# A change to a kernel

A Trainium2 kernel in Tile. Each change is traced through the code before it is run; then its result is given, and at the end why.

## The inputs

From the reference program:

~~~python
D_MODEL = 1024
BATCH = 1
SEQ = 2048
DEPTH = 1
DEC_BATCH = 8
DEC_SEQ = 1
PAST_LEN = 16384
PAGE_SIZE = 128
EPS = 1e-6
D_LRU = D_MODEL
LRU_BLOCKS = 8
LRU_BW = D_LRU // LRU_BLOCKS
LRU_C = 8.0
CONV_W = 4
GLA_HEADS = 4
GLA_DV = D_MODEL // GLA_HEADS
GLA_DK = GLA_DV // 2
GLA_RANK = 16
GLA_TAU = 16.0
GLA_CHUNK = 64
D_GLA = GLA_HEADS * GLA_DV
D_MIX = D_LRU + D_GLA
IN_SIZES = (D_LRU, D_LRU, GLA_HEADS * GLA_DK, GLA_HEADS * GLA_DK, D_GLA, GLA_RANK, D_GLA)
D_IN = sum(IN_SIZES)
SPLITS = [int(s) for s in np.cumsum(IN_SIZES)[:-1]]
kernel_name = "hymba_rglru_gla_adaln_step"
_drawn_inputs = setup_inputs
def setup_inputs(seed: int = 0) -> dict:
    key = jax.random.key(seed)
    ks = jax.random.split(key, 24)
    nrm = lambda k, s, sc: jax.random.normal(k, s, jnp.float32) * sc
    u = jax.random.uniform(ks[14], (DEPTH, D_LRU), jnp.float32, 0.9, 0.999)
    s = u ** (1.0 / LRU_C)
    lru_lambda = jnp.log(s) - jnp.log1p(-s)
    return {
        "x_prompt": nrm(ks[0], (BATCH, SEQ, D_MODEL), 1.0),
        "x_sample": nrm(ks[1], (DEC_BATCH, DEC_SEQ, D_MODEL), 1.0),
        "state_lru_h": nrm(ks[2], (DEPTH, DEC_BATCH, D_LRU), 0.5),
        "state_lru_conv": nrm(ks[3], (DEPTH, DEC_BATCH, CONV_W - 1, D_LRU), 1.0),
        "state_gla": nrm(ks[4], (DEPTH, DEC_BATCH, GLA_HEADS, GLA_DK, GLA_DV), 1.0),
        "c_prompt": nrm(ks[5], (BATCH, D_MODEL), 1.0),
        "c_sample": nrm(ks[6], (DEC_BATCH, D_MODEL), 1.0),
        "g_norm": 1.0 + nrm(ks[7], (DEPTH, D_MODEL), 0.02),
        "w_ada": nrm(ks[8], (DEPTH, D_MODEL, 3 * D_MODEL), 0.5 * D_MODEL ** -0.5),
        "b_ada": nrm(ks[9], (DEPTH, 3 * D_MODEL), 0.02),
        "w_in": nrm(ks[10], (DEPTH, D_MODEL, D_IN), D_MODEL ** -0.5),
        "conv_w": nrm(ks[11], (DEPTH, CONV_W, D_LRU), CONV_W ** -0.5),
        "conv_b": nrm(ks[12], (DEPTH, D_LRU), 0.02),
        "w_gate_x": nrm(ks[13], (DEPTH, LRU_BLOCKS, LRU_BW, LRU_BW), LRU_BW ** -0.5),
        "b_gate_x": nrm(ks[15], (DEPTH, D_LRU), 0.02),
        "w_gate_a": nrm(ks[16], (DEPTH, LRU_BLOCKS, LRU_BW, LRU_BW), LRU_BW ** -0.5),
        "b_gate_a": nrm(ks[17], (DEPTH, D_LRU), 0.02),
        "lru_lambda": lru_lambda,
        "w_gla_g2": nrm(ks[18], (DEPTH, GLA_RANK, GLA_HEADS * GLA_DK), GLA_RANK ** -0.5),
        "b_gla_g2": nrm(ks[19], (DEPTH, GLA_HEADS * GLA_DK), 0.02),
        "g_gla_norm": 1.0 + nrm(ks[20], (DEPTH, GLA_HEADS, GLA_DV), 0.02),
        "w_out": nrm(ks[21], (DEPTH, D_MIX, D_MODEL), D_MIX ** -0.5),
        "g_final": 1.0 + nrm(ks[22], (D_MODEL,), 0.02),
    }
def setup_inputs(seed=0):
    import zlib
    import numpy as np
    out = dict(_drawn_inputs(seed))
    spreads = {}
    factors = {'b_gate_x': 8.0, 'b_gate_a': 8.0, 'b_gla_g2': 5.926, 'g_gla_norm': 8.0, 'g_final': 2.796}
    for name, (base, spread) in spreads.items():
        noise = np.random.default_rng([zlib.crc32(name.encode()), seed]).standard_normal(out[name].shape)
        drawn = base * np.exp(spread * noise) if base else spread * noise
        out[name] = __import__('jax').numpy.asarray(drawn.astype(out[name].dtype))
    for name, factor in factors.items():
        out[name] = (out[name] * factor).astype(out[name].dtype)
    return out
~~~

## The kernel

This version passes the check below. Parts that the changes do not touch are left out, as marked.

~~~python
# ... lines 1 to 5 stand in the diff
from concourse._compat import with_exitstack
F32 = mybir.dt.float32
F32R = mybir.dt.float32r
I32 = mybir.dt.int32
AF = mybir.ActivationFunctionType
OP = mybir.AluOpType
P = 128
D = 1024
KT = D // P
T = 2048
TH = T // 2
NS = 8
H = 4
DK = 128
DV = 256
# ... lines 21 to 28 stand in the diff
SEGS = (((0, 512), (512, 512)), ((0, 384), (384, 384), (768, 264)))
HEADS = (3, 0, 1, 2)
LRU_TILES = ((0,), (1, 2), (3, 4), (5, 6, 7))
def dram(ap, off, pattern):
    return bass.AP(tensor=ap.tensor, offset=ap.offset + off, ap=pattern)
@with_exitstack
def hybrid_kernel(ctx, tc, i, o):
    nc = tc.nc
    V, S, G, PE, SP = nc.vector, nc.scalar, nc.gpsimd, nc.tensor, nc.sync
    const = ctx.enter_context(tc.tile_pool(name="const", bufs=1))
    dpool = ctx.enter_context(tc.tile_pool(name="dpool", bufs=1, space=bass.MemoryType.DRAM))
    psum = ctx.enter_context(tc.tile_pool(name="psum", bufs=1, space=bass.MemoryType.PSUM))
    def acc():
        return psum.tile([P, 512], F32, tag="acc", name="acc", bufs=4)
    def tps():
        return psum.tile([P, 512], F32, tag="tp", name="tp", bufs=2)
# ... lines 45 to 47 left out
    ident = const.tile([P, P], F32, name="ident")
    p1 = ExitStack()
    cp = p1.enter_context(tc.tile_pool(name="cp", bufs=1))
    hnp = p1.enter_context(tc.tile_pool(name="hnp", bufs=1))
    wp = p1.enter_context(tc.tile_pool(name="wp", bufs=2))
    xp = p1.enter_context(tc.tile_pool(name="xp", bufs=2))
    xp.tile([P, PAD_XP], F32, name="pad", bufs=1)
    jp = xp.tile([P, 512], I32, tag="f512", name="jp")[:, :P]
    G.iota(jp, pattern=[[1, P]], base=0, channel_multiplier=-1)
    V.tensor_scalar(ident, jp, 0.0, None, op0=OP.is_equal)
# ... lines 58 to 72 left out
    vecT = cp.tile([P, KT, NROW], F32, name="vecT")
    sc = cp.tile([P, KT, 32], F32, tag="sc", name="sc")
    V.memset(sc, 0.0)
    Gm = cp.tile([P, KT, 9], F32, name="Gm")
    Sh = cp.tile([P, KT, 9], F32, name="Sh")
    gsc = cp.tile([P, KT], F32, name="gsc")
    hbx = cp.tile([P, KT], F32, name="hbx")
    hba = cp.tile([P, KT], F32, name="hba")
    lc2 = cp.tile([P, KT], F32, name="lc2")
    lc4 = cp.tile([P, KT], F32, name="lc4")
    St = [cp.tile([P, DV], F32, name=f"S{h}") for h in range(H)]
# ... lines 84 to 89 stand in the diff
        x = pool.tile([P, 16], F32, tag="rs_x", name="rs_x", bufs=1)[:rows, :n]
        V.tensor_scalar(x, ss, scale, EPS, op0=OP.mult, op1=OP.add)
        V.tensor_scalar(t.bitcast(I32), x.bitcast(I32), 1, None, op0=OP.logical_shift_right)
        V.tensor_scalar(y.bitcast(I32), t.bitcast(I32), -1, 0x5F3759DF, op0=OP.mult, op1=OP.add)
        for it in range(3):
            V.tensor_tensor(t, y, y, op=OP.mult)
            V.scalar_tensor_tensor(t, t, -0.5, x, op0=OP.mult, op1=OP.mult)
            V.scalar_tensor_tensor(out if it == 2 else y, t, 1.5, y, op0=OP.add, op1=OP.mult)
    gls = hnp.tile([48, TH + NS], F32R, name="gls")
    hnp.tile([P, PAD], F32, name="pad")
    hh = hnp.tile([P, KT, TH + 64], F32R, name="hh")
    hl = hnp.tile([P, KT, TH + 64], F32R, name="hl")
# ... lines 102 to 116 stand in the diff
            pt = tps().rearrange("p (k t) -> p k t", k=2)
            f = xp.tile([P, 2, 256], F32, tag="f512", name="hnf")
            for kt in range(2):
                for j in range(2):
                    PE.transpose(pt[:, kt, j * P:(j + 1) * P],
                                 xt[j][:, (k2 + kt) * P:(k2 + kt + 1) * P], ident)
            S.activation(f[:, 0], pt[:, 0], AF.Identity, scale=Gm[:, k2, 8:9], bias=Sh[:, k2, 8:9])
# ... lines 124 to 129 stand in the diff
            q = 2 * g + j
            if q in (0, 1, 7):
                x = xp.tile([P, TH + NS], F32, tag="xt", name="xt")[:, :D]
            elif q == 2:
                x = gp.tile([P, D], F32, tag="on", name="xo")
            else:
                x = gp.tile([P, D], F32, tag="vh" if q < 5 else "vl", name="xv", bufs=2)
            t0 = TH + q * P
            SP.dma_start(x, i["x_prompt"][0, t0:t0 + P])
            xt.append(x)
        normalize(xp, xt)
        return xt
    fs = cp.tile([P, KT, NS], F32, name="fs")
    def modulate_samples(pool, xn):
        pt = tps()[:, :64].rearrange("p (k b) -> p k b", b=NS)
        for kt in range(KT):
            PE.transpose(pt[:, kt], xn[:NS, kt * P:(kt + 1) * P], ident[:NS, :NS])
        V.tensor_tensor(fs, pt, Gm[:, :, :NS], op=OP.mult)
        V.tensor_tensor(fs, fs, Sh[:, :, :NS], op=OP.add)
    def hn_sample():
        c = slice(TH, TH + NS)
# ... lines 151 to 174 stand in the diff
    def value_mm(ps, c, w, n, kts):
        for kt in range(*kts):
            hi, lo, _ = w[kt // 4]
            PE.matmul(ps, hh[:, kt, c], hi[:, kt % 4], start=kt == 0, stop=False)
# ... lines 179 to 272 stand in the diff
        la = st.tile([P, KT], F32, name="la")
        lb = st.tile([P, KT], F32, name="lb")
        S.activation(la, vecT[:, :, R_LAM], AF.Abs)
        S.activation(la, la, AF.Exp, scale=-1.0)
        S.activation(la, la, AF.Ln, bias=1.0)
        V.tensor_scalar(lb, vecT[:, :, R_LAM], 0.0, None, op0=OP.min)
# ... lines 279 to 284 stand in the diff
        V.tensor_scalar(ml[:, 1:2], jc, -2.0 * RANK, None, op0=OP.is_gt)
        V.tensor_tensor(ml[:, 0:1], ml[:, 0:1], ml[:, 1:2], op=OP.mult)
        V.tensor_scalar(ml[:, 1:2], ml[:, 0:1], -1.0, 1.0, op0=OP.mult, op1=OP.add)
        V.tensor_copy(g2h, g2r)
# ... lines 289 to 309 stand in the diff
            a, b = hh[:, kt, c0:c0 + n], hl[:, kt, c0:c0 + n]
# ... lines 311 to 317 stand in the diff
        (G if half == 1 and ct in LRU_TILES[3][1:] else S).dma_start(
            mixd[t0:t0 + npr // P, :, ct].rearrange("t p c -> p t c"),
            y[:, :npr].rearrange("p (t c) -> p t c", c=P))
        if npr < n:
            V.tensor_copy(mixs[:, ct, :NS], y[:, npr:n])
    pend = []
    clock = [0, 0]
    def after(units, fn, gla=False):
        clock[1] += 1
        heapq.heappush(pend, (clock[0] + units, clock[1], fn, gla))
    def tick(units=1.0):
# ... lines 329 to 335 left out
        while any(e[3] for e in pend):
# ... lines 337 to 340 left out
    def ada_gate():
        pg = acc()
        def step(kt):
            w = xp.tile([P, TH + NS], F32, tag="xt", name="xt")[:, :D]
            SP.dma_start(w, i["w_ada"][0, kt * P:(kt + 1) * P, 2 * D:])
            def mm():
                for g in range(4):
                    PE.matmul(pg[32 * g:32 * g + 32, :256], sc[:, kt], w[:, g * 256:(g + 1) * 256],
                              start=kt == 0, stop=kt == KT - 1)
                if kt + 2 < KT:
                    step(kt + 2)
                if kt == KT - 1:
                    gr = xp.tile([P, 512], F32, tag="f512", name="gr")[:, :256]
                    S.copy(gr, pg[:, :256])
                    SP.dma_start(gated, gr)
# ... lines 356 to 373 stand in the diff
        vs = gp.tile([P, DV], F32, tag="os", name="vs")
        ps = acc()
        for kt in range(KT):
            raw = w[kt // 4][2]
            for g in range(4):
                PE.matmul(ps[32 * g:32 * g + NS, :n4], fs[:, kt], raw[:, kt % 4, g * n4:(g + 1) * n4],
                          start=kt == 0, stop=kt == KT - 1)
        for g in range(4):
            r = slice(32 * g, 32 * g + NS)
            (S.copy if g % 2 else V.tensor_copy)(vs[r, :min(n4, DV - g * n4)], ps[r, :min(n4, DV - g * n4)])
        for g in range(4):
            c = slice(g * n4, min((g + 1) * n4, DV))
# ... lines 386 to 411 stand in the diff
        ps = acc()
        PE.matmul(ps[:, :n], g2s[:, h * DK:(h + 1) * DK], gls[:, c0:c0 + n], start=True, stop=True)
        ps = ps[:, :n]
        b2 = vecT[:, h, R_BG2:R_BG2 + 1]
        xb = gp.tile([P, 512], F32, tag="xb", name="xb", bufs=3)[:, :n]
        e = gp.tile([P, 512], F32, tag="e", name="e", bufs=2)[:, :n]
        S.activation(e, ps, AF.Abs, bias=b2)
        V.tensor_scalar(xb, ps, b2, 0.0, op0=OP.add, op1=OP.min)
        S.activation(e, e, AF.Exp, scale=-1.0)
# ... lines 421 to 431 stand in the diff
            S.activation(smp[:, 2], b[:, npr:n], AF.Exp, scale=1.0 / 16)
        b3 = b[:, :npr].rearrange("p (c t) -> p c t", t=P)
        for c in range(nch):
            V.tensor_tensor_scan(b3[:, c], b3[:, c], b3[:, c], 0.0, op0=OP.add, op1=OP.bypass)
        f = gp.tile([P, 8], F32, tag="f", name="f", bufs=3)
        V.tensor_copy(f[:, 0:1], b3[:, 0, 63:64])
        V.tensor_tensor(f[:, 1:1 + nch], b3[:, :, 127], b3[:, :, 63], op=OP.subtract)
        if nch > 1:
            V.tensor_tensor(f[:, 1:nch], f[:, 1:nch], b3[:, 1:, 63], op=OP.add)
        mid = gp.tile([P, 4], F32, tag="mid", name="mid")
        V.tensor_copy(mid[:, :nch], b3[:, :, 63])
        S.activation(f[:, :1 + nch], f[:, :1 + nch], AF.Exp, scale=1.0 / 16)
        V.tensor_tensor(b3, b3, mid[:, :nch, None].to_broadcast([P, nch, P]), op=OP.subtract)
        e2 = gp.tile([P, 512], F32, tag="e", name="e", bufs=2)
# ... lines 446 to 461 stand in the diff
        return e1, e2, f, smp
    def gla_start(half, h, s, prep):
        qi, ki, f, _ = prep
        c0, n = SEGS[half][s]
        nch = min(n, TH - c0) // P
        first = half == 0 and s == 0
        pa = tps()
        pk = tps()
        for c in range(nch):
            t = slice(c * P, (c + 1) * P)
# ... lines 472 to 479 left out
        kT = [xp.tile([P, 512], F32R, tag="f512", name="kTh"), gp.tile([P, 512], F32R, tag="kTl", name="kTl")]
        S.copy(kT[0][:, :nch * P], pk[:, :nch * P])
        V.tensor_tensor(kT[1][:, :nch * P], pk[:, :nch * P], kT[0][:, :nch * P].bitcast(F32), op=OP.subtract)
        on = gp.tile([P, 4, DV], F32, tag="on", name="on")
        ss = gp.tile([P, 4], F32, tag="oss", name="oss")
# ... lines 485 to 487 left out
    def gla_chunk(half, h, s, c, prep, run, v):
        qi, _, f, _ = prep
        kT, on, ss = run
        first = half == 0 and s == 0 and c == 0
        t = slice(c * P, (c + 1) * P)
        pkv = psum.tile([P, 512], F32, tag="kv", name="pkv", bufs=1)[:, :DV]
        tt = SEGS[half][s][0] // P + c
        vh, vl = [x[tt // 4][:, tt % 4] for x in v]
# ... lines 496 to 498 left out
        po = psum.tile([P, 512], F32, tag="o", name="po", bufs=1)[:, :DV]
# ... lines 500 to 510 left out
    def gla_norm(nch, run):
        _, on, ss = run
        rs = gp.tile([P, 4], F32, tag="ors", name="ors")
# ... lines 514 to 516 left out
    def sample_state(h, smp, b0, st):
        if b0 == 0:
            st[:] = [cp.tile([P, NS, 32], F32, tag="sc", name="qm"), gp.tile([P, DV], F32, tag="os", name="os")]
            V.memset(st[0], 0.0)
        qm, os_ = st
        po = psum.tile([P, 512], F32, tag="o", name="po", bufs=1)[:, :DV]
        vb = xp.tile([P, 4, DV], F32, tag="xt", name="xt")
        SP.dma_start(vb, dram(vsd, (h * NS + b0) * DV, [[0, P], [DV, 4], [1, DV]]))
        s0 = xp.tile([P, 4, DV], F32, tag="xt", name="xt")
# ... lines 526 to 537 left out
        V.tensor_tensor(os_, os_, po, op=OP.add)
        ss = gp.tile([P, 4], F32, tag="oss2", name="oss2")
        rs = gp.tile([P, 4], F32, tag="ors2", name="ors2")
# ... lines 541 to 544 left out
        ps = project(w, c0, n)
        z = lp.tile([P, 512], F32, tag="zs", name="zs", bufs=4)[:, :n]
        S.activation(z, ps, AF.Tanh, scale=0.5)
        V.scalar_tensor_tensor(z, z, 1.0, ps, op0=OP.add, op1=OP.mult)
        return z
    def gla_out(half, h, s, on, os_, zs):
        c0, n = SEGS[half][s]
        nch = min(n, TH - c0) // P
        for dt in range(2):
            pt = tps()
            for c in range(nch):
                PE.transpose(pt[:, c * P:(c + 1) * P], on[:, c, dt * P:(dt + 1) * P], ident)
            if os_ is not None:
                PE.matmul(pt[:, nch * P:n], os_[:, dt * P:(dt + 1) * P], sel4, start=True, stop=True)
            ct = 2 * h + dt
            z = zs[dt]
            V.scalar_tensor_tensor(z, pt[:, :n], gsc[:, ct:ct + 1], z, op0=OP.mult, op1=OP.mult)
# ... lines 562 to 570 stand in the diff
            if c == 0:
                prep[s, "run"] = gla_start(half, h, s, prep[s])
                after(1.5 if half else 1, lambda: chunks(s, 1), True)
                return
            gla_chunk(half, h, s, c - 1, prep[s], prep[s, "run"], v)
            if c < nch:
                after(1, lambda: chunks(s, c + 1), True)
                return
            gla_norm(nch, prep[s, "run"])
            after(2.5 if half else 1 if s + 1 < ns else 2, lambda: finish(s), True)
            if s + 1 < ns:
                after(0, lambda: chunks(s + 1, 0), True)
            elif half == 1:
                SP.dma_start(o[4][0, 0, h], St[h])
        def finish(s):
            if (s, 1) not in zs or (s == 2 and os_[0] is None):
                after(1, lambda: finish(s), True)
                return
            gla_out(half, h, s, prep[s, "run"][1], os_[0] if s == 2 else None, [zs[s, 0], zs[s, 1]])
        def sample(smp, b0):
# ... lines 591 to 607 stand in the diff
            for dt in range(2):
                zs[s, dt] = silu2(wz[dt], c0, n)
                tick()
    def lru_units(half, last_a=None):
        n = TH + half * NS
        n_ = slice(0, n)
        pr = slice(0, TH)
        sm = slice(TH, TH + NS)
        def t_(tag, dt=F32, extra=0):
            return lp.tile([P, TH + NS + extra], dt, tag=tag, name=tag)
        def conv(j, s, xa, cv, xh, xl):
            c0, sn = SEGS[half][s]
# ... lines 620 to 668 left out
        def out(j, s, h, z):
# ... lines 670 to 672 left out
            c0, sn = SEGS[half][s]
# ... lines 674 to 677 left out
        def xa_load(j):
# ... lines 679 to 686 left out
            raw = lp.tile([P, 2, P], F32, tag="wgr", name="wgr")
# ... lines 688 to 691 left out
            parts[j] = dpool.tile([P, 2, 2, P], F32, tag=f"wg{j}", name="parts")
            SP.dma_start(parts[j], wg.bitcast(F32))
            return t
        def xa_unit(t, s):
# ... lines 696 to 702 left out
            c0, sn = SEGS[half][s]
# ... lines 704 to 711 left out
        def za_unit(t, s):
            c0, sn = SEGS[half][s]
# ... lines 714 to 717 left out
    def lru(half, js):
        xa_load, xa_unit, za_load, za_unit = lru_units(half)
        ss = range(len(SEGS[half]))
# ... lines 721 to 727 left out
    def lru_last_a(js):
        xa_load, xa_unit, za_load, za_unit = lru_units(0)
        xt = [hn_load(0)]
# ... lines 731 to 756 left out
    mp = ctx.enter_context(tc.tile_pool(name="mp", bufs=1, side="right", reuse_waits="tile"))
# ... lines 758 to 770 left out
    def load_mix(tt, pool, raw, pieces=((0, 8), (8, KM))):
# ... lines 772 to 785 left out
        return mp.tile([P, D], F32, tag="raw", name="mr", bufs=2).rearrange("p (k t) -> p k t", t=P)
# ... lines 787 to 789 left out
        raws[k] = pool.tile([P, D], F32, tag=tag, name="raw", bufs=bufs)
# ... lines 791 to 794 left out
        V.tensor_tensor(wol[k], raws[k], woh[k].bitcast(F32), op=OP.subtract)
# ... lines 796 to 808 left out
    xa_load, xa_unit, za_load, za_unit = lru_units(
        1, lambda: xp.tile([P, TH + NS], F32, tag="xt", name="xt"))
# ... lines 811 to 821 left out
    wo = ctx.enter_context(tc.tile_pool(name="wo", bufs=1, reuse_waits="tile"))
# ... lines 823 to 843 left out
        V.tensor_tensor(gbc, gbc, bgt, op=OP.add)
# ... lines 845 to 855 left out
    class Out:
        def __init__(self, tt, m=P):
            self.m = m
            self.x = wo.tile([P, D], F32, tag="x", name="x", bufs=3)[:m]
            self.r = [wo.tile([P, 512], F32, tag="f512", name="r", bufs=2)[:m] for _ in range(2)]
            self.ss = wo.tile([P, 4], F32, tag="ss", name="ss")[:m]
            self.n = 0
            src = i["x_prompt"][0, tt * P:(tt + 1) * P] if tt < 16 else i["x_sample"].rearrange("b s d -> (b s) d")
            self.dst = o[0][0, tt * P:(tt + 1) * P] if tt < 16 else o[1].rearrange("b s d -> (b s) d")
            SP.dma_start(self.x, src)
        def piece(self, c, ps, g):
# ... lines 867 to 870 left out
            junk = wo.tile([P, 512], mybir.dt.bfloat16, tag="junk", name="junk")
# ... lines 872 to 880 left out
        def finish(self):
            m, b, ss = self.m, self.ss[:, 3:4], self.ss[:, self.n - 1:self.n]
# ... lines 883 to 895 left out
    def state_outputs():
        for n in range(2):
            pt = tps()
# ... lines 899 to 906 left out
    ps = {(tt, n): acc() for tt in range(2) for n in range(2)}
# ... lines 908 to 918 left out
        for tt, z1 in ((0, q + 1), (1, q + 1 - 2)):
# ... lines 920 to 936 left out
    for n in range(2):
        pt = tps()
# ... lines 939 to 946 left out
    for tt in range(2, 16):
        x = Out(tt)
        for c in lasts if tt == 15 else halves:
            pt = acc()[:, :c.stop - c.start]
# ... lines 951 to 976 left out
~~~

## The check

Each version is built for the chip and then run in the instruction-level simulator with its race detector on. The run must end, and the outputs must be finite and agree with the reference within bounds. A version can fail by a data race, a semaphore race, a deadlock, NaN or inf, wrong values, a read of memory that it has not written, or a refusal by the build. The simulator fills memory that was never written with NaN and refuses most reads of bytes that still belong to an earlier tile. Tile gives a tile its slot at its first write; tiles of one tag take their slots in the order in which the code first writes them, while other ready work may be reordered; a deadlock over slots is found when the kernel is built. The race detector takes semaphore waits and drains, with what follows from them, as order. Queue order serves between TensorE's matmuls and transposes, except in the row-tile case below; on another engine it does not order a compute instruction's write after an earlier compute instruction's read, whatever the distance. It also counts as data races, when nothing orders them, two engines on one PSUM bank and 32-partition quadrant, reads included; two matmuls from different row tiles of one tiling mode into one bank and quadrant; and two Pool instructions in which different Q7 cores both read or both write the same 16 partitions, the cores being counted from each operand's start partition. A wait on an engine's compute instruction covers its earlier compute instructions. Most reads of SBUF or PSUM bytes last written under another tensor's name are refused, padding included.

## Change 1, to the kernel above

~~~diff
--- before.py
+++ after.py
@@ -1,5 +1,5 @@
 import heapq
-from contextlib import ExitStack
+from contextlib import ExitStack, contextmanager
 import concourse.bass as bass
 import concourse.tile as tile
 from concourse import mybir
@@ -21,8 +21,8 @@
 RANK = 16
 EPS = 1e-6
 XA, ZA, Q0, K0, V0, GLR, ZG = 0, 1024, 2048, 2560, 3072, 4096, 4112
-R_CONV, R_H0, R_GN, R_CW, R_CB, R_BX, R_BA, R_LAM, R_BADA, R_GG, R_BG2 = (
-    0, 24, 32, 33, 37, 38, 39, 40, 41, 44, 45)
+R_BADA, R_GN, R_CONV, R_H0, R_CW, R_CB, R_BX, R_BA, R_LAM, R_GG, R_BG2 = (
+    0, 3, 4, 28, 36, 40, 41, 42, 43, 44, 45)
 NROW = 46
 KM = 16
 PAD, PAD_XP, PAD_WO = 16, 32, 32
@@ -84,6 +84,19 @@
     xac = cp.tile([P, KT, 3], F32, name="xac")
     hc = cp.tile([P, KT], F32, name="hc")
     g2s = cp.tile([48, H * DK], F32R, name="g2s")
+    last = {}
+    @contextmanager
+    def in_order():
+        traced = nc.cur_bb.bb.instructions
+        before = {id(x) for x in traced}
+        yield
+        for x in list(traced):
+            if id(x) in before or x.engine == SP.engine:
+                continue
+            if x.engine in last:
+                tc.add_manual_dep(x, last[x.engine].name, mybir.DependencyInfo(
+                    mybir.DependencyClass.NoSync, mybir.DependencyReason.DATA), reason="in_order")
+            last[x.engine] = x
     def rsqrt(pool, out, ss, n, rows, scale):
         y = pool.tile([P, 16], F32, tag="rs_y", name="rs_y", bufs=1)[:rows, :n]
         t = pool.tile([P, 16], F32, tag="rs_t", name="rs_t", bufs=1)[:rows, :n]
@@ -102,15 +115,21 @@
     def square_sum(pool, out, x, m, n, tag="f512"):
         junk = pool.tile([P, 1024], mybir.dt.bfloat16, tag=tag, name="junk", bufs=2)
         S.activation(junk[:m, :n], x, AF.Square, accum_out=out)
+    def squares(pool, xt, m=P, tag="f512", ss=None, j0=0):
+        if ss is None:
+            ss = pool.tile([P, 4], F32, tag="ss", name="ss", bufs=2)
+        for j, x in enumerate(xt, j0):
+            square_sum(pool, ss[:m, j:j + 1], x[:m], m, D, tag)
+        return ss
+    def scales(pool, ss, n, m=P):
+        rs = pool.tile([P, 4], F32, tag="rs", name="rs", bufs=2)
+        rsqrt(pool, rs[:m, :n], ss[:m, :n], n, m, 1.0 / D)
+        return rs
+    def times(xt, rs, m=P, j0=0):
+        for j, x in enumerate(xt, j0):
+            V.tensor_scalar(x[:m], x[:m], rs[:m, j:j + 1], None, op0=OP.mult)
     def normalize(pool, xt, m=P, tag="f512"):
-        ss = pool.tile([P, 4], F32, tag="ss", name="ss", bufs=2)
-        rs = pool.tile([P, 4], F32, tag="rs", name="rs", bufs=2)
-        n = len(xt)
-        for j, x in enumerate(xt):
-            square_sum(pool, ss[:m, j:j + 1], x[:m], m, D, tag)
-        rsqrt(pool, rs[:m, :n], ss[:m, :n], n, m, 1.0 / D)
-        for j, x in enumerate(xt):
-            V.tensor_scalar(x[:m], x[:m], rs[:m, j:j + 1], None, op0=OP.mult)
+        times(xt, scales(pool, squares(pool, xt, m, tag), len(xt), m), m)
     def modulate(xt, g, kts):
         c = slice(g * 256, (g + 1) * 256)
         for k2 in range(kts[0], kts[1], 2):
@@ -124,6 +143,23 @@
             S.activation(f[:, 1], pt[:, 1], AF.Identity, scale=Gm[:, k2 + 1, 8:9], bias=Sh[:, k2 + 1, 8:9])
             G.tensor_scalar(hh[:, k2:k2 + 2, c], f, 1.0, 0.0, op0=OP.mult, op1=OP.add)
             V.tensor_tensor(hl[:, k2:k2 + 2, c], f, hh[:, k2:k2 + 2, c].bitcast(F32), op=OP.subtract)
+    def turn(xt, k):
+        pt = tps()
+        for m, kt in enumerate(k):
+            for j, x in enumerate(xt):
+                PE.transpose(pt[:, (m * len(xt) + j) * P:(m * len(xt) + j + 1) * P], x[:, kt * P:(kt + 1) * P], ident)
+        return pt
+    def apply(pt, t0, k, m):
+        c = slice(t0 * P, (t0 + m) * P)
+        f = xp.tile([P, 512], F32, tag="f512", name="hnf")
+        w = m * P
+        for j, kt in enumerate(k):
+            S.activation(f[:, j * w:(j + 1) * w], pt[:, j * w:(j + 1) * w], AF.Identity,
+                         scale=Gm[:, kt, 8:9], bias=Sh[:, kt, 8:9])
+        h, l = [y[:, k[0]:k[-1] + 1, c] for y in (hh, hl)]
+        f = f.rearrange("p (k t) -> p k t", t=w)
+        G.tensor_scalar(h, f, 1.0, 0.0, op0=OP.mult, op1=OP.add)
+        V.tensor_tensor(l, f, h.bitcast(F32), op=OP.subtract)
     def hn_load(g):
         xt = []
         for j in range(2):
@@ -151,24 +187,37 @@
         V.tensor_copy(hh[:, :, c], fs)
         V.tensor_tensor(hl[:, :, c], fs, hh[:, :, c].bitcast(F32), op=OP.subtract)
     parts = {}
-    def weights(col, n, k0=0, nk=KT, samples=False):
+    stores, splits = [], []
+    def weights(col, n, k0=0, nk=KT, samples=False, both=None, later=False):
         q = 48 if n == DV else 0
         c = slice(q, q + nk * n)
-        both = wp.tile([P, 2, 1088], F32R, tag="w", name="w", bufs=3)
+        if both is None:
+            both = wp.tile([P, 2, 1088], F32R, tag="w", name="w", bufs=3)
         hi, lo = [both[:, j, c].rearrange("p (k n) -> p k n", n=n) for j in range(2)]
         known = (col, k0) in parts
         raw = None
         if samples or not known:
             raw = wp.tile([P, 1088], F32, tag="wr", name="wr")[:, :nk * n].rearrange("p (k n) -> p k n", n=n)
             SP.dma_start(raw, i["w_in"][0, k0 * P:(k0 + nk) * P, col:col + n].rearrange("(k p) n -> p k n", p=P))
+        split = [lambda: S.copy(hi, raw),
+                 lambda: V.tensor_tensor(lo, raw, hi.bitcast(F32), op=OP.subtract)]
         if known:
             SP.dma_start(both[:, :, c].bitcast(F32), parts[col, k0])
         else:
-            S.copy(hi, raw)
-            V.tensor_tensor(lo, raw, hi.bitcast(F32), op=OP.subtract)
+            splits.extend(split)
+            if not later:
+                split_parts()
             parts[col, k0] = dpool.tile([P, 2, nk * n], F32, tag=f"w{col}_{k0}", name="parts")
-            SP.dma_start(parts[col, k0], both[:, :, c].bitcast(F32))
+            stores.append((parts[col, k0], both[:, :, c].bitcast(F32)))
+            if not later:
+                store_parts()
         return hi, lo, raw
+    def split_parts(n=2):
+        for _ in range(n):
+            splits.pop(0)()
+    def store_parts():
+        while stores:
+            SP.dma_start(*stores.pop(0))
     def value_weights(h, samples):
         n = DV + (RANK if h == HEADS[0] else 0)
         return [weights(V0 + h * DV, n, k0, 4, samples) for k0 in (0, 4)]
@@ -179,94 +228,32 @@
             PE.matmul(ps, hh[:, kt, c], lo[:, kt % 4], start=False, stop=False)
             PE.matmul(ps, hl[:, kt, c], hi[:, kt % 4], start=False, stop=kt == KT - 1)
     begun = {}
-    def begin_values(tts):
+    def begin_values(tts, kts):
         for tt in tts:
-            begun[tt] = acc() if tt < 4 else psum.tile([P, 512], F32, tag="o", name="po", bufs=1)
-            value_mm(begun[tt][:, :DV + RANK], slice(tt * P, (tt + 1) * P), wv0, DV + RANK, (0, 4))
-    with tc.tile_pool(name="start", bufs=1) as st:
-        xt0 = [xp.tile([P, TH + NS], F32, tag="xt", name="xt")[:, :D] if 4 <= t < 6 else
-               st.tile([P, D], F32, name=f"x{t}") for t in range(8)]
-        def load_x(t):
-            SP.dma_start(xt0[t], i["x_prompt"][0, t * P:(t + 1) * P])
-        wa = []
-        def load_ada(hf, kt):
-            w = st.tile([P, 2, 512], F32, tag="wada", name="wada", bufs=8)
-            SP.dma_start(w, dram(i["w_ada"], kt * P * 3 * D + hf * 512, [[3 * D, P], [D, 2], [1, 512]]))
-            wa.append(w)
-        crow = st.tile([P, D], F32, tag="crow", name="crow")[:9]
-        rows = st.tile([NROW, D], F32, tag="rows", name="rows")
-        V.memset(rows, 0.0)
-        SP.dma_start(crow[:NS], i["c_sample"])
-        SP.dma_start(crow[NS:], i["c_prompt"])
-        early = [
-            (R_BADA, 3, D, i["b_ada"].rearrange("a (r d) -> (a r) d", r=3)), (R_GN, 1, D, i["g_norm"]),
-            (R_CONV, 24, D, i["state_lru_conv"].rearrange("a b j d -> (a b j) d")),
-            (R_H0, 8, D, i["state_lru_h"][0]), (R_CW, 4, D, i["conv_w"][0]), (R_CB, 1, D, i["conv_b"]),
-            (R_BX, 1, D, i["b_gate_x"]), (R_BA, 1, D, i["b_gate_a"]), (R_LAM, 1, D, i["lru_lambda"]),
-            (R_GG, 1, D, i["g_gla_norm"].rearrange("a h d -> a (h d)")), (R_BG2, 1, 512, i["b_gla_g2"])]
-        def load_rows(a, b):
-            for r, n, w, src in early[a:b]:
-                SP.dma_start(rows[r:r + n, :w], src)
+            if tt not in begun:
+                begun[tt] = acc()
+            value_mm(begun[tt][:, :DV + RANK], slice(tt * P, (tt + 1) * P), wv0, DV + RANK, kts)
+    stx = ExitStack()
+    st = stx.enter_context(tc.tile_pool(name="start", bufs=1))
+    def x_pair(n):
+        x = st.tile([P, 2, D], F32, tag=f"x{n % 2}", name="x")
+        return [x[:, 0], x[:, 1]]
+    xt0 = x_pair(0) + x_pair(1)
+    def load_x(t):
+        SP.dma_start(xt0[t], i["x_prompt"][0, t * P:(t + 1) * P])
+    crow = st.tile([P, D], F32, tag="crow", name="crow")[:9]
+    rows = st.tile([NROW, D], F32, tag="rows", name="rows")
+    g2r = st.tile([48, 512], F32, name="g2r")
+    bsc = st.tile([P, KT], F32, name="bsc")
+    def load_rows(q, rws):
+        for r, n, w, src in rws:
+            q.dma_start(rows[r:r + n, :w], src)
+    def vectors(a, b):
+        pv = tps().rearrange("p (k r) -> p k r", r=64)
         for kt in range(KT):
-            load_ada(0, kt)
-            load_rows(2 * kt, 2 * kt + 2)
-            if kt == 4:
-                load_x(0)
-                load_x(1)
-        load_x(2)
-        wv0 = [weights(V0 + HEADS[0] * DV, DV + RANK, 0, 4)]
-        for t in (3, 4, 5):
-            load_x(t)
-        for kt in range(KT):
-            if kt == 6:
-                load_x(6)
-                wv0.append(weights(V0 + HEADS[0] * DV, DV + RANK, 4, 4))
-            load_ada(1, kt)
-        load_x(7)
-        xsr = st.tile([P, D], F32, tag="crow", name="xsr")
-        SP.dma_start(xsr[:NS], i["x_sample"].rearrange("b s d -> (b s) d"))
-        g2r = st.tile([48, 512], F32, name="g2r")
-        SP.dma_start(g2r, dram(i["w_gla_g2"], 0, [[0, 3], [H * DK, RANK], [1, H * DK]]))
-        pc = tps()[:, :72].rearrange("p (k r) -> p k r", r=9)
-        for kt in range(KT):
-            PE.transpose(pc[:, kt], crow[:, kt * P:(kt + 1) * P], ident[:9, :9])
-        s9 = sc[:, :, :9]
-        S.activation(s9, pc, AF.Tanh, scale=0.5)
-        V.scalar_tensor_tensor(s9, s9, 1.0, pc, op0=OP.add, op1=OP.mult)
-        V.tensor_scalar(s9, s9, 0.5, None, op0=OP.mult)
-        bsc = st.tile([P, KT], F32, name="bsc")
-        def vectors():
-            pv = tps().rearrange("p (k r) -> p k r", r=64)
-            for kt in range(KT):
-                PE.transpose(pv[:, kt, :NROW], rows[:, kt * P:(kt + 1) * P], ident[:NROW, :NROW])
-            V.tensor_copy(vecT, pv[:, :, :NROW])
-            V.tensor_scalar(bsc, vecT[:, :, R_BADA + 1], 1.0, None, op0=OP.add)
-        def ada(hf):
-            pa = psum.tile([P, 512], F32, tag="kv", name="pa", bufs=1)
-            for kt in range(KT):
-                for q in range(2):
-                    for n in range(2):
-                        g = 2 * q + n
-                        w = wa[hf * KT + kt][:, n].rearrange("p (c q m) -> p c q m", c=2, q=2)[:, :, q]
-                        PE.matmul(pa[32 * g:32 * g + 32, :256], sc[:, kt], w, start=kt == 0, stop=kt == KT - 1)
-            ar = st.tile([P, 256], F32, tag="ar", name="ar")
-            V.tensor_copy(ar, pa[:, :256])
-            pt = tps()[:, :256]
-            for c in range(2):
-                PE.transpose(pt[:, c * P:(c + 1) * P], ar[:, c * P:(c + 1) * P], ident)
-            pt = pt.rearrange("p (k n r) -> p k n r", k=4, n=2)
-            k = slice(4 * hf, 4 * hf + 4)
-            V.tensor_tensor(Sh[:, k], pt[:, :, 0, :9], vecT[:, k, R_BADA:R_BADA + 1].to_broadcast([P, 4, 9]), op=OP.add)
-            V.tensor_tensor(Gm[:, k], pt[:, :, 1, :9], bsc[:, k, None].to_broadcast([P, 4, 9]), op=OP.add)
-            V.tensor_tensor(Gm[:, k], Gm[:, k], vecT[:, k, R_GN:R_GN + 1].to_broadcast([P, 4, 9]), op=OP.mult)
-        vectors()
-        ada(0)
-        normalize(st, xt0[0:2], P, "junk")
-        normalize(st, xt0[2:4], P, "junk")
-        modulate(xt0[0:2], 0, (0, 4))
-        begin_values((0, 1))
-        modulate(xt0[2:4], 1, (0, 4))
-        begin_values((2, 3))
+            PE.transpose(pv[:, kt, :b], rows[:b, kt * P:(kt + 1) * P], ident[:b, :b])
+        V.tensor_copy(vecT[:, :, a:b], pv[:, :, a:b])
+    def constants():
         V.tensor_scalar(hbx, vecT[:, :, R_BX], 0.5, None, op0=OP.mult)
         V.tensor_scalar(hba, vecT[:, :, R_BA], 0.5, None, op0=OP.mult)
         V.tensor_scalar(gsc, vecT[:, :, R_GG], 0.5, None, op0=OP.mult)
@@ -279,6 +266,7 @@
         V.tensor_tensor(la, lb, la, op=OP.subtract)
         V.tensor_scalar(lc2, la, 4.0, None, op0=OP.mult)
         V.tensor_scalar(lc4, la, -2.0, None, op0=OP.mult)
+    def rank_weights():
         g2h = st.tile([48, 512], F32R, tag="rows", name="g2h")
         ml = st.tile([P, 2], F32, name="ml")
         V.tensor_scalar(ml[:, 0:1], jc, -float(RANK), None, op0=OP.is_le)
@@ -289,21 +277,168 @@
         V.tensor_tensor(g2r, g2r, g2h.bitcast(F32), op=OP.subtract)
         V.tensor_scalar(g2r, g2r, ml[:48, 0:1], None, op0=OP.mult)
         V.scalar_tensor_tensor(g2s, g2h.bitcast(F32), ml[:48, 1:2], g2r, op0=OP.mult, op1=OP.add)
-        normalize(st, xt0[4:6], P, "junk")
-        modulate(xt0[4:6], 2, (0, 4))
-        begin_values((4,))
-        ada(1)
-        for g in range(2):
-            modulate(xt0[2 * g:2 * g + 2], g, (4, 8))
-        modulate(xt0[4:6], 2, (4, 8))
-        normalize(st, xt0[6:8], P, "junk")
-        modulate(xt0[6:8], 3, (0, 8))
-        normalize(st, [xsr], NS, "junk")
-        modulate_samples(st, xsr)
-    lp = p1.enter_context(tc.tile_pool(name="lp", bufs=1, reuse_waits="tile"))
+    with tc.tile_pool(name="ada", bufs=1, side="right") as ap:
+        wa = []
+        def load_ada(c):
+            for kt in (0, 4):
+                for n in range(2):
+                    w = ap.tile([P, 4, 256], F32, tag="wada", name="wada", bufs=8)
+                    SP.dma_start(w, dram(i["w_ada"], kt * P * 3 * D + n * D + c * 256,
+                                         [[3 * D, P], [P * 3 * D, 4], [1, 256]]))
+                    wa.append(w)
+        SP.dma_start(crow[:NS], i["c_sample"])
+        SP.dma_start(crow[NS:], i["c_prompt"])
+        G.memset(rows, 0.0)
+        load_rows(SP, [
+            (R_BADA, 3, D, i["b_ada"].rearrange("a (r d) -> (a r) d", r=3)), (R_GN, 1, D, i["g_norm"])])
+        load_x(0)
+        load_x(1)
+        load_ada(0)
+        wv0 = [weights(V0 + HEADS[0] * DV, DV + RANK, 0, 4, later=True)]
+        load_x(2)
+        load_x(3)
+        load_rows(G, [
+            (R_CONV, 24, D, i["state_lru_conv"].rearrange("a b j d -> (a b j) d")),
+            (R_H0, 8, D, i["state_lru_h"][0]), (R_CW, 4, D, i["conv_w"][0]), (R_CB, 1, D, i["conv_b"]),
+            (R_BX, 1, D, i["b_gate_x"]), (R_BA, 1, D, i["b_gate_a"]), (R_LAM, 1, D, i["lru_lambda"]),
+            (R_GG, 1, D, i["g_gla_norm"].rearrange("a h d -> a (h d)")), (R_BG2, 1, 512, i["b_gla_g2"])])
+        S.dma_start(g2r, dram(i["w_gla_g2"], 0, [[0, 3], [H * DK, RANK], [1, H * DK]]))
+        load_ada(1)
+        wv0.append(weights(V0 + HEADS[0] * DV, DV + RANK, 4, 4, later=True))
+        load_ada(2)
+        load_ada(3)
+        pc = tps()[:, :72].rearrange("p (k r) -> p k r", r=9)
+        s9 = sc[:, :, :9]
+        pa = psum.tile([P, 4, P], F32, tag="kv", name="pa", bufs=1)
+        def ada(c, kts):
+            for kt in range(*kts):
+                for q in range(2):
+                    for n in range(2):
+                        g = 2 * q + n
+                        PE.matmul(pa[32 * g:32 * g + 32, c], sc[:, kt],
+                                  wa[4 * c + kt // 4 * 2 + n][:, kt % 4, q * P:(q + 1) * P],
+                                  start=kt == 0, stop=kt == KT - 1)
+        def ada_end(c):
+            ar = st.tile([P, P], F32, tag="ar", name="ar", bufs=2)
+            V.tensor_copy(ar, pa[:, c])
+            pt = psum.tile([P, 512], F32, tag="o", name="pt", bufs=1)[:, :P]
+            PE.transpose(pt, ar, ident)
+            pt = pt.rearrange("p (k n r) -> p k n r", k=2, n=2)
+            k = slice(2 * c, 2 * c + 2)
+            V.tensor_tensor(Sh[:, k], pt[:, :, 0, :9], vecT[:, k, R_BADA:R_BADA + 1].to_broadcast([P, 2, 9]), op=OP.add)
+            V.tensor_tensor(Gm[:, k], pt[:, :, 1, :9], bsc[:, k, None].to_broadcast([P, 2, 9]), op=OP.add)
+            V.tensor_tensor(Gm[:, k], Gm[:, k], vecT[:, k, R_GN:R_GN + 1].to_broadcast([P, 2, 9]), op=OP.mult)
+        with in_order():
+            for kt in range(KT):
+                PE.transpose(pc[:, kt], crow[:, kt * P:(kt + 1) * P], ident[:9, :9])
+            S.activation(s9, pc, AF.Tanh, scale=0.5)
+            V.scalar_tensor_tensor(s9, s9, 1.0, pc, op0=OP.add, op1=OP.mult)
+            V.tensor_scalar(s9, s9, 0.5, None, op0=OP.mult)
+            ada(0, (0, 4))
+            normalize(st, xt0[0:2], P, "junk")
+            vectors(0, 4)
+            V.tensor_scalar(bsc, vecT[:, :, R_BADA + 1], 1.0, None, op0=OP.add)
+            ada(0, (4, KT))
+            pt = turn(xt0[0:2], (0, 1))
+            ada_end(0)
+            apply(pt, 0, (0, 1), 2)
+            split_parts()
+            begin_values((0, 1), (0, 2))
+            normalize(st, xt0[2:4], P, "junk")
+            ada(1, (0, 4))
+            apply(turn(xt0[2:4], (0, 1)), 2, (0, 1), 2)
+            ada(1, (4, KT))
+            for c in range(1, 4):
+                k = (2 * c, 2 * c + 1)
+                if c > 1:
+                    ada(c, (0, KT))
+                pt = [turn(xt0, (kt,)) for kt in k]
+                ada_end(c)
+                begin_values((2, 3) if c == 1 else range(4), (2 * c - 2, 2 * c))
+                if c == 2:
+                    split_parts(1)
+                    rank_weights()
+                for kt in k:
+                    apply(pt[kt % 2], 0, (kt,), 4)
+                if c == 1:
+                    split_parts(1)
+            vectors(4, NROW)
+    wkq0 = [weights(K0 + HEADS[0] * DK, DK, later=True)]
+    xt0 = [None] * 4 + [xp.tile([P, TH + NS], F32, tag="xt", name="xt")[:, :D] for t in range(2)] + x_pair(1)
+    load_x(4)
+    load_x(5)
+    load_x(6)
+    load_x(7)
+    wkq0.append(weights(Q0 + HEADS[0] * DK, DK, both=st.tile([P, 2, D], F32R, tag="x0", name="wq"), later=True))
+    xsr = st.tile([P, D], F32, tag="crow", name="xsr")
+    SP.dma_start(xsr[:NS], i["x_sample"].rearrange("b s d -> (b s) d"))
+    def first_head():
+        h = HEADS[0]
+        n = DV + RANK
+        v = vh, vl = new_values()
+        def evict(tt, ps):
+            hi, lo = vh[tt // 4][:, tt % 4], vl[tt // 4][:, tt % 4]
+            S.copy(hi, ps[:, :DV])
+            V.tensor_tensor(lo, ps[:, :DV], hi.bitcast(F32), op=OP.subtract)
+            return low_rank(ps[:, DV:n], slice(0, P), tt * P, st)
+        def second(g, u):
+            x = xt0[4 + 2 * g:6 + 2 * g]
+            apply(turn(x, (2 * u, 2 * u + 1)), 4 + 2 * g, (2 * u, 2 * u + 1), 2)
+        def pair(a, kts):
+            for kt in range(*kts):
+                for tt in (a, a + 1):
+                    if tt not in begun:
+                        begun[tt] = acc()
+                    value_mm(begun[tt][:, :n], slice(tt * P, (tt + 1) * P), wv0, n, (kt, kt + 1))
+        with in_order():
+            split_parts()
+            ranks = []
+            ss = squares(st, xt0[4:5], P, "junk")
+            for tt in range(4):
+                value_mm(begun[tt][:, :n], slice(tt * P, (tt + 1) * P), wv0, n, (6, KT))
+                ranks.append(evict(tt, begun[tt]))
+            squares(st, xt0[5:8], P, "junk", ss, 1)
+            def middle():
+                for f in ranks:
+                    f()
+                rs = scales(st, ss, 4)
+                times(xt0[4:6], rs)
+                split_parts()
+                return rs
+            pk, rs = project(wkq0[0], 0, 512, middle)
+            d1 = gla_decay(0, h, 0, True)
+            second(0, 0)
+            second(0, 1)
+            dec = gla_decay(0, h, 0, False, d1)
+            times(xt0[6:8], rs, P, 2)
+            pq = project(wkq0[1], 0, 512)
+            second(0, 2)
+            second(0, 3)
+            prep = gla_qk(0, h, 0, None, None, dec, pk, pq)
+            pair(4, (0, 4))
+            second(1, 0)
+            second(1, 1)
+            pair(4, (4, KT))
+            second(1, 2)
+            second(1, 3)
+            ranks = [evict(tt, begun[tt]) for tt in (4, 5)]
+            pair(6, (0, KT))
+            ranks += [evict(tt, begun[tt]) for tt in (6, 7)]
+        store_parts()
+        with tc.issue_after(last[V.engine]), tc.issue_after(last[S.engine]):
+            normalize(st, [xsr], NS, "junk")
+        def rest():
+            for f in ranks:
+                f()
+        return v, prep, rest
     gpx = ExitStack()
     gp = gpx.enter_context(tc.tile_pool(name="gp", bufs=1, side="right", reuse_waits="tile"))
-    def project(w, c0, n):
+    lp = None
+    def open_lp():
+        nonlocal lp
+        stx.close()
+        lp = p1.enter_context(tc.tile_pool(name="lp", bufs=1, reuse_waits="tile"))
+    def project(w, c0, n, mid=None):
         hi, lo, _ = w
         ps = acc()
         for kt in range(KT):
@@ -311,7 +446,9 @@
             PE.matmul(ps[:, :n], hi[:, kt], a, start=kt == 0, stop=False)
             PE.matmul(ps[:, :n], hi[:, kt], b, start=False, stop=False)
             PE.matmul(ps[:, :n], lo[:, kt], a, start=False, stop=kt == KT - 1)
-        return ps[:, :n]
+            if mid and kt == 3:
+                r = mid()
+        return (ps[:, :n], r) if mid else ps[:, :n]
     def spill(y, ct, half, c0, n):
         npr = min(n, TH - c0)
         t0 = (half * TH + c0) // P
@@ -356,18 +493,20 @@
             after(1.5, mm)
         step(0)
         step(1)
-    def low_rank(src, r, t0):
+    def low_rank(src, r, t0, pool=None):
         m = r.stop - r.start
-        g48 = gp.tile([P, 48], F32R, tag="g48", name="g48", bufs=2)
+        g48 = (pool or gp).tile([P, 48], F32R, tag="g48", name="g48", bufs=4 if pool else 2)
         V.tensor_copy(g48[r, :RANK], src)
         V.tensor_copy(g48[r, RANK:2 * RANK], src)
         V.tensor_tensor(g48[r, 2 * RANK:], src, g48[r, :RANK].bitcast(F32), op=OP.subtract)
         q = t0 // P % 4
-        if q == 0:
-            pt48[0] = tps()
-        PE.transpose(pt48[0][:48, q * P:q * P + m], g48[r].bitcast(F32), ident[r, r])
-        if q == 3 or t0 == TH:
-            V.tensor_copy(gls[:, t0 - q * P:t0 + m], pt48[0][:48, :q * P + m])
+        def turn48():
+            if q == 0:
+                pt48[0] = tps()
+            PE.transpose(pt48[0][:48, q * P:q * P + m], g48[r].bitcast(F32), ident[r, r])
+            if q == 3 or t0 == TH:
+                V.tensor_copy(gls[:, t0 - q * P:t0 + m], pt48[0][:48, :q * P + m])
+        return turn48
     pt48 = [None]
     def sample_values(h, w, n):
         n4 = n // 4
@@ -386,26 +525,24 @@
             SP.dma_start(vsd[h][:, c], vs[32 * g:32 * g + NS, :c.stop - c.start])
         if n > DV:
             r = slice(96, 96 + NS)
-            low_rank(ps[r, DV - 3 * n4:n4], r, TH)
+            low_rank(ps[r, DV - 3 * n4:n4], r, TH)()
+    def new_values():
+        return [[gp.tile([P, 4, DV], F32R, tag=tag, name=tag, bufs=2) for _ in range(2)] for tag in ("vh", "vl")]
     def values(half, h, w):
         first = h == HEADS[0]
         n = DV + (RANK if first else 0)
-        vh, vl = [[gp.tile([P, 4, DV], F32R, tag=tag, name=tag, bufs=2) for _ in range(2)] for tag in ("vh", "vl")]
+        vh, vl = new_values()
         if half == 1:
             sample_values(h, w, n)
         for tt in range(8):
             c = slice(tt * P, (tt + 1) * P)
-            if half == 0 and first and tt in begun:
-                ps = begun[tt]
-                value_mm(ps[:, :n], c, w, n, (4, KT))
-            else:
-                ps = acc()
-                value_mm(ps[:, :n], c, w, n, (0, KT))
+            ps = acc()
+            value_mm(ps[:, :n], c, w, n, (0, KT))
             hi, lo = vh[tt // 4][:, tt % 4], vl[tt // 4][:, tt % 4]
             S.copy(hi, ps[:, :DV])
             V.tensor_tensor(lo, ps[:, :DV], hi.bitcast(F32), op=OP.subtract)
             if first:
-                low_rank(ps[:, DV:n], slice(0, P), tt * P)
+                low_rank(ps[:, DV:n], slice(0, P), tt * P)()
             tick(0.5)
         return vh, vl
     def decay(h, c0, n):
@@ -421,11 +558,14 @@
         S.activation(e, e, AF.Ln, bias=1.0)
         V.tensor_tensor(xb, xb, e, op=OP.subtract)
         return xb
-    def gla_decay(half, h, s):
+    def gla_decay(half, h, s, begin=None, b=None):
         c0, n = SEGS[half][s]
         nch = min(n, TH - c0) // P
         npr = nch * P
-        b = decay(h, c0, n)
+        if b is None:
+            b = decay(h, c0, n)
+        if begin:
+            return b
         smp = None
         if npr < n:
             smp = gp.tile([P, 3, NS], F32, tag="smp", name="smp")
@@ -446,16 +586,18 @@
         S.activation(e2[:, :npr], b[:, :npr], AF.Exp, scale=-1.0 / 16)
         S.activation(b[:, :npr], b[:, :npr], AF.Exp, scale=1.0 / 16)
         return b, e2, f, smp
-    def gla_qk(half, h, s, wq, wk, dec):
+    def gla_qk(half, h, s, wq, wk, dec, pk=None, pq=None):
         c0, n = SEGS[half][s]
         npr = min(n, TH - c0)
         e1, e2, f, smp = dec
-        pk = project(wk, c0, n)
+        if pk is None:
+            pk = project(wk, c0, n)
         V.tensor_tensor(e2[:, :npr], pk[:, :npr], e2[:, :npr], op=OP.mult)
         if smp is not None:
             V.tensor_copy(smp[:, 1], pk[:, npr:n])
         tick()
-        pq = project(wq, c0, n)
+        if pq is None:
+            pq = project(wq, c0, n)
         V.scalar_tensor_tensor(e1[:, :npr], pq[:, :npr], DK ** -0.5, e1[:, :npr], op0=OP.mult, op1=OP.mult)
         if smp is not None:
             V.tensor_scalar(smp[:, 0], pq[:, npr:n], DK ** -0.5, None, op0=OP.mult)
@@ -562,9 +704,13 @@
             spill(z, 8 + ct, half, c0, n)
     def gla_head(half, h, wv=None):
         ns = len(SEGS[half])
-        v = values(half, h, wv or value_weights(h, half == 1))
-        wk = weights(K0 + h * DK, DK)
-        wq = weights(Q0 + h * DK, DK)
+        if wv:
+            wk, wq = wkq0
+            v, prep0, rest = first_head()
+        else:
+            v = values(half, h, value_weights(h, half == 1))
+            wk = weights(K0 + h * DK, DK)
+            wq = weights(Q0 + h * DK, DK)
         prep, zs, os_, state = {}, {}, [None], []
         def chunks(s, c):
             nch = min(SEGS[half][s][1], TH - SEGS[half][s][0]) // P
@@ -591,17 +737,26 @@
             sample_state(h, smp, b0, state)
             if b0:
                 os_[0] = state[1]
-        dec = gla_decay(half, h, 0)
+        if not wv:
+            dec = gla_decay(half, h, 0)
         for s in range(ns):
-            prep[s] = gla_qk(half, h, s, wq, wk, dec)
+            if wv and s == 0:
+                prep[s] = prep0
+                rest()
+            else:
+                prep[s] = gla_qk(half, h, s, wq, wk, dec)
             if s + 1 < ns:
                 dec = gla_decay(half, h, s + 1)
             if s == 0:
-                after(1, lambda: chunks(0, 0), True)
+                after(2 if wv else 1, lambda: chunks(0, 0), True)
             tick()
         if half == 1:
             after(1, lambda: sample(prep[2][3], 0), True)
             after(3, lambda: sample(prep[2][3], 4), True)
+        if wv:
+            modulate_samples(st, xsr)
+            constants()
+            open_lp()
         wz = [weights(ZG + (2 * h + dt) * P, P) for dt in range(2)]
         for s in range(ns):
             c0, n = SEGS[half][s]
~~~

### Trace

1. The hunks in order:
- Import: adds `contextmanager`.
- Row constants: `R_BADA` is 0, `R_GN` 3, `R_CONV` 4, and the rest follow up to 45.
- `in_order()`: chains every non-SP instruction traced in its block to the previous one on its engine.
- `normalize` is split into `squares`, `scales`, `times`; `turn` and `apply` are added (tags `tp`, `f512`; writes `hh`, `hl`).
- `weights`: gains `both` and `later`, with queues `splits` and `stores`.
- `begin_values`: takes a kt range and uses tag `acc`.
- `start` pool: now an ExitStack, with tags `x0`, `x1`, `crow`, `rows`, `ar`, plus `g2r`, `bsc`.
- `vectors` takes a row range `(a, b)`; `constants()` and `rank_weights()` become functions.
- `ada` pool: `wada` tiles [P,4,256], 8 slots; `pa` on bank `kv`, `pt` on bank `o`.
- `first_head`, `open_lp`; `project` with `mid`; `low_rank` returns its transpose; `gla_decay`, `gla_qk` and `gla_head` take precomputed parts.

2. Row constants. The sizes 3, 1, 24, 8, 4, 1, 1, 1, 1, 1, 1 give starts 0, 3, 4, 28, 36, 40, 41, 42, 43, 44, 45 and a sum of 46, equal to `NROW`. `vectors(0, 4)` transposes `rows[:4]`, which holds `b_ada` and `g_norm`; `ada_end` needs no other rows. All reads start at partition 0, and the unfilled half of row 45 is covered by `G.memset(rows, 0.0)`.

3. `squares(pool, xt, m=P, tag=..., ss=None, j0=0)`: does `ss[:m, j:j+1]` hit written columns? In `first_head` the first call writes column 0 and the second, with j0=1, columns 1 to 3. `scales(st, ss, 4)` reads 0 to 3. Consistent. `times(xt0[6:8], rs, P, 2)` reads columns 2 and 3.

4. `wada` counts. Each `load_ada(c)` appends 4 tiles, in order (kt 0, n 0), (0, 1), (4, 0), (4, 1). Index `4 * c + kt // 4 * 2 + n` gives 0, 1 for kt 0 to 3 and 2, 3 for kt 4 to 7 at c=0; at c=3, kt=7, n=1 it is 15, the last of 16. With 8 slots, loads for c=2 wait for c=0's matmuls, which come first. That holds.

5. `pa` bank. `ada(c)` writes columns c*128 to c*128+127 of four 32-partition quadrants. Each chunk's `start` clears the whole bank's written bits on its quadrant. Chunk 0 ends at `ada(0, (4, KT))` before chunk 1 starts, and later chunks follow their predecessors whole, so no open group is cleared. Data survives a clear, as the Trainium skill's PSUM page states, so `V.tensor_copy(ar, pa[:, c])` reads good sums.

6. `splits` order. wv0[0] queues S.copy and V.subtract, as does wv0[1]. `split_parts()` after chunk 0 takes the first two; c=1 takes one and c=2 one, so both halves of wv0[1] are done by c=2. `begin_values` at c=2 uses kts (2, 4), from wv0[0]; at c=3 it uses (4, 6), from wv0[1]. The two later weights queue four more, popped twice in `first_head`.

7. Tag `rows`. The `start` pool has `bufs=1`. Two tiles carry the tag: `rows = st.tile([NROW, D], F32, tag="rows", name="rows")` and, in `rank_weights()`, `g2h = st.tile([48, 512], F32R, tag="rows", name="g2h")`. Does the old tile still have a reader when the new one is first written? The old block ran `vectors()` before `g2h` was made, and that read all 46 rows. Now the loop has, at c == 2, `split_parts(1)` then `rank_weights()`, while `vectors(4, NROW)` stands after the loop. Its `PE.transpose(pv[:, kt, :b], rows[:b, ...])` reads `rows`. So `g2h`'s slot is free only after those eight transposes: a tile's release depends on all its accessors.

8. Can the scheduler move those transposes ahead of the copy into `g2h`? Both lie inside one `with in_order():`. The chain adds a NoSync edge from each PE instruction to the PE instruction traced before it, and likewise on VectorE. Writing the places at c=2:
- V: `V.tensor_copy(g2h, g2r)` comes before `V.tensor_tensor(l, f, h...)` of `apply(pt[0], 0, (4,), 4)` and of kt=5.
- PE at c=3: `begin_values(range(4), (4, 6))` runs `value_mm` on kt 4 and 5, whose third matmul reads `hl[:, kt, c]`.
- PE after the loop: the transposes of `vectors(4, NROW)`.

9. The cycle, followed round: copy into `g2h` waits for the slot of `rows`; that waits for the last transposes of `vectors(4, NROW)`; these are chained behind the PE matmuls of c=3; those need `hl` for kt 4 and 5; those writes are chained on VectorE behind the copy into `g2h`. Four links, none depending on timing. `turn(xt0, (6,))` gives a second loop of the same kind: it needs a `tp` slot, two in all, held by c=2's `pt` tiles until c=2's `apply` is done. Its S reads also lead to `f` slots that VectorE must free.

10. Could anything break a link? `x.engine == SP.engine` exempts only SP. `last` is updated for every PE and VectorE instruction. `g2h` is written in the same tag as `rows` with no `bufs` override, so there is one slot. No other call of `vectors` covers rows 4 to 45 earlier. The link stands.

11. Remaining places. The `wq` tile under `x0` [P,2,D] takes the slot of the pair x0/x1, whose last readers are c=3's turns: earlier in order, no cycle. `xsr` takes `crow` after the `pc` transposes. `lp` opens after `constants()` and after `modulate_samples`, so `stx.close()` comes after the last `st` writes. `low_rank` in `first_head` uses 4 `g48` slots; the first four `turn48` calls run in `middle()`, before the next four tiles. `pk` and `pq` share the four `acc` slots with `begun[4]` and `begun[5]`, after `begun[0..3]` are evicted. `constants()` reads `vecT` rows from `vectors(4, NROW)`, traced earlier.

12. Weighing: one fault is found, the single `rows` slot claimed by `g2h` before the last read of `rows`, inside per-engine ordered chains. It holds on every schedule and would be met when slots are allocated, before any simulation. SBUF space for the new pools cannot be totalled from the printed lines. The forecast is a deadlock over slots, found by the build.

Verdict before the run: it deadlocks (chance of passing: 4 in 100).

### Result

The version deadlocked.

~~~text
DeadlockException: Deadlock detected!
Tile qm_6156 (needed by I-6158, InstMemset from kernel.py::662) is waiting for a slot of tag 'sc' of pool 'cp' (bufs=1); all of that tag's slots are held by sc_99.
Tile g2h_482 (needed by I-488, InstTensorCopy from kernel.py::276) is waiting for a slot of tag 'rows' of pool 'start' (bufs=1); all of that tag's slots are held by rows_126.
Tile wr_1148 (needed by I-1149, InstDMACopy from kernel.py::201) is waiting for a slot of tag 'wr' (without tag= or offset=, a tile's tag is its name) of pool 'wp' (bufs=2); all of that tag's slots are held by wr_593, wr_604.
Tile xt_1384 (needed by I-1385, InstDMACopy from kernel.py::482) is waiting for a slot of tag 'xt' (without tag= or offset=, a tile's tag is its name) of pool 'xp' (bufs=2); all of that tag's slots are held by xt_596, xt_597.
If the tiles on a line above must be live at the same time, raise bufs= for their tag or give some of them another tag.
  line 1129, in kernel: nc = build({n: inputs[n].shape for n in _INS})
  line 1122, in build: with tile.TileContext(nc) as tc:
~~~

## Trying a fix

Steps 7 to 9 found it: g2h_482 wants the one `rows` slot that rows_126 holds for `vectors(4, NROW)`. The lines for qm_6156, wr_1148 and xt_1384 show later waits. Calling `rank_weights()` after `vectors(4, NROW)` breaks the cycle without more SBUF.

~~~diff
--- before.py
+++ after.py
@@ -358,5 +358,4 @@
                 if c == 2:
                     split_parts(1)
-                    rank_weights()
                 for kt in k:
                     apply(pt[kt % 2], 0, (kt,), 4)
@@ -364,4 +363,5 @@
                     split_parts(1)
             vectors(4, NROW)
+            rank_weights()
     wkq0 = [weights(K0 + HEADS[0] * DK, DK, later=True)]
     xt0 = [None] * 4 + [xp.tile([P, TH + NS], F32, tag="xt", name="xt")[:, :D] for t in range(2)] + x_pair(1)
~~~

All accessors of `rows` now precede the copy into `g2h` on every chain, so the slot comes free. `g2s` is still traced before its first reader, `gla_decay` in `first_head`, and the second split of `wv0[1]` stays at c == 2. No tile is added. The left-out tile behind `jc` must live slightly longer, across four more `f512` tiles. The main risk is a fault in `first_head` or in the pools that the deadlock hid. Chance of passing: 77 in 100.

The patched version passed the check.

The pass confirms that no deadlock over slots is left and that the simulated patched version, not run on a chip, gives right values. It cures the fault for the check with no order added beyond the moved call. Given up is the place of `rank_weights()` inside the loop: its VectorE instructions now follow those of the last chunk. The `jc` remark rests on a left-out line. A separate slot for `g2h`, at 2 KiB more per partition, is another repair; the printed lines do not show whether it fits.

## Why change 1 failed

The check states that a tile gets its slot at its first write. That write waits for every accessor of the slot's earlier tile, because the release of a tile depends on all of them. In the earlier kernel `g2h` already used tag `rows`, but the full `vectors()` was traced before it, and no `in_order()` chain tied the last readers to work behind the new tile's first write.

On a chip. The build stops while the instructions are being ordered, so no program exists and nothing reaches a chip.

The trace in hindsight. The forecast was right. Step 7 decided it, and the build's message confirms the wait for the slot of `rows`; steps 8 and 10 and the first loop of step 9 close the cycle from the code. Step 9 is false in part: "gives a second loop of the same kind". The c=2 `pt` tiles are read only by ScalarE. Their two `f` slots were last used by the c=1 applies, whose VectorE reads come before `V.tensor_copy(g2h, g2r)`. Both `tp` slots can therefore free, and c=3's turns are not held there. Step 9 also missed an earlier block: `PE.transpose(pt, ar, ident)` in `ada_end(3)` waits for `V.tensor_copy(ar, pa[:, c])`, which is chained behind the copy into `g2h`. The build's message names no tile of tag `tp` or `f512`, which agrees. The pass of the patched version does not test this point, because moving the call would have broken such a loop too. It does answer the SBUF space that step 12 left open, since the patch adds no tile.

To carry over. When a change adds order between instructions or moves an accessor of a tile later, check the slots of each tag: no accessor of the tile whose slot is taken over may wait, by data or by order, for the new tile's first write.
